# A change to a kernel

A Trainium2 kernel in raw Bass. Each change is traced through the code before it is run; then its result is given, and at the end why.

## The inputs

From the reference program:

~~~python
D_MODEL = 1024
BATCH = 1
SEQ = 2048
DEPTH = 1
DEC_BATCH = 8
DEC_SEQ = 1
PAST_LEN = 2048
PAGE_SIZE = 128
HEAD_DIM = 64
N_HEADS = 8
D_ATT = N_HEADS * HEAD_DIM
D_CONV = D_MODEL - D_ATT
D_MIX = D_ATT + D_CONV
DILATED_CFGS = ((128, 1), (512, 4), (2048, 16))
WIN_MAX = max(w for w, _ in DILATED_CFGS)
ATT_BLK = 128
CONV_W = 31
NUM_BUCKETS = 32
MAX_DISTANCE = WIN_MAX
N_GROUPS = 4
EXPERTS_PER_GROUP = 8
N_EXPERTS = N_GROUPS * EXPERTS_PER_GROUP
TOP_K = 2
D_EXPERT = 512
EXPERT_BLK = 128
EPS = 1e-6
NEG_INF = -1e30
D_IN = 3 * D_ATT + 2 * D_CONV
kernel_name = 'hybrid_dilated_attn_conformer_conv_hmoe_step'
_drawn_inputs = setup_inputs
def setup_inputs(seed: int = 0) -> dict:
    key = jax.random.key(seed)
    ks = jax.random.split(key, 26)
    nrm = lambda k, s, sc: jax.random.normal(k, s, jnp.float32) * sc
    D = D_MODEL
    return {
        'x_prompt': nrm(ks[0], (BATCH, SEQ, D), 1.0),
        'x_sample': nrm(ks[1], (DEC_BATCH, DEC_SEQ, D), 1.0),
        'cache_k': nrm(ks[2], (DEPTH, DEC_BATCH, WIN_MAX, N_HEADS, HEAD_DIM), 1.0),
        'cache_v': nrm(ks[3], (DEPTH, DEC_BATCH, WIN_MAX, N_HEADS, HEAD_DIM), 1.0),
        'state_conv': nrm(ks[4], (DEPTH, DEC_BATCH, CONV_W - 1, D_CONV), 0.5),
        'c_prompt': nrm(ks[5], (BATCH, D), 1.0),
        'c_sample': nrm(ks[6], (DEC_BATCH, D), 1.0),
        'rel_bias': nrm(ks[7], (NUM_BUCKETS, N_HEADS), 0.1),
        'w_ada': nrm(ks[8], (DEPTH, D, 6 * D), 0.5 * D ** -0.5),
        'b_ada': nrm(ks[9], (DEPTH, 6 * D), 0.01),
        'g_norm1': 1.0 + nrm(ks[10], (DEPTH, D), 0.01),
        'w_in': nrm(ks[11], (DEPTH, D, D_IN), D ** -0.5),
        'conv_w': nrm(ks[12], (DEPTH, CONV_W, D_CONV), CONV_W ** -0.5),
        'conv_b': nrm(ks[13], (DEPTH, D_CONV), 0.01),
        'ln_g': 1.0 + nrm(ks[14], (DEPTH, D_CONV), 0.01),
        'ln_b': nrm(ks[15], (DEPTH, D_CONV), 0.01),
        'w_out': nrm(ks[16], (DEPTH, D_MIX, D), D_MIX ** -0.5),
        'g_norm2': 1.0 + nrm(ks[17], (DEPTH, D), 0.01),
        'w_router_group': nrm(ks[18], (DEPTH, D, N_GROUPS), D ** -0.5),
        'b_router_group': nrm(ks[19], (DEPTH, N_GROUPS), 0.01),
        'w_router_expert': nrm(ks[20], (DEPTH, D, N_EXPERTS), D ** -0.5),
        'b_router_expert': nrm(ks[21], (DEPTH, N_EXPERTS), 0.01),
        'w_expert_gate': nrm(ks[22], (DEPTH, N_EXPERTS, D, D_EXPERT), D ** -0.5),
        'w_expert_up': nrm(ks[23], (DEPTH, N_EXPERTS, D, D_EXPERT), D ** -0.5),
        'w_expert_down': nrm(ks[24], (DEPTH, N_EXPERTS, D_EXPERT, D), D_EXPERT ** -0.5),
        'g_final': 1.0 + nrm(ks[25], (D,), 0.01),
    }
def setup_inputs(seed=0):
    import zlib
    import numpy as np
    out = dict(_drawn_inputs(seed))
    spreads = {}
    factors = {'rel_bias': 8.0,
     'b_ada': 3.798,
     'g_norm1': 5.799,
     'conv_b': 8.0,
     'ln_g': 8.0,
     'ln_b': 8.0,
     'g_norm2': 7.69,
     'b_router_group': 8.0,
     'b_router_expert': 15.304,
     'g_final': 32.063}
    for name, (base, spread) in spreads.items():
        noise = np.random.default_rng([zlib.crc32(name.encode()), seed]).standard_normal(out[name].shape)
        drawn = base * np.exp(spread * noise) if base else spread * noise
        out[name] = jnp.asarray(drawn.astype(out[name].dtype))
    for name, factor in factors.items():
        out[name] = (out[name] * factor).astype(out[name].dtype)
    return out
~~~

## The kernel

This version passes the check below. Parts that the changes do not touch are left out, as marked.

~~~python
from contextlib import ExitStack
import math
import numpy as np
import concourse.bass as bass
import concourse.mybir as mybir
from concourse.alu_op_type import AluOpType as ALU
F32 = mybir.dt.float32
F32R = mybir.dt.float32r
I32 = mybir.dt.int32
U32 = mybir.dt.uint32
ACT = mybir.ActivationFunctionType
AX = mybir.AxisListType
ds = bass.ds
P = 128
SEQ = 2048
DEC = 8
D = 1024
KD = D // P
HEADS = 8
DH = 64
DATT = HEADS * DH
DCONV = D - DATT
KC = DCONV // P
# ... lines 24 to 40 left out
MAXBLK = NEXP + (2 * ROWS) // P + 1
ADA_RING = 3
SMALL_ROWS = 32
# ... lines 44 to 46 left out
MOD_FIRST = 2 * D // 512
def t5_bucket(dist):
    n = np.maximum(np.asarray(dist), 0)
    half = BUCKETS // 2
# ... lines 51 to 53 left out
def constant_columns():
# ... lines 55 to 86 left out
    dec = np.zeros((P, 3 * P + 3))
# ... lines 88 to 99 left out
    at, cols = {}, []
    n = 0
    for name, a in parts.items():
        at[name] = (n, a.shape[1])
        cols.append(np.asarray(a, np.float32))
        n += a.shape[1]
    return at, np.ascontiguousarray(np.concatenate(cols, axis=1))
def decoder_step(nc, t, const_at, stop_after=99):
    with ExitStack() as whole:
        def persistent(name, shape, dt=F32):
            return whole.enter_context(nc.sbuf_tensor(name, shape, dt))
        K = persistent("K", [P, const_at["band"][0]])
        def const(name, rows=P):
            n, w = const_at[name]
            return K[0:rows, n:n + w]
        scratch = {
            "mod": nc.dram_tensor("mod_rows", [DEC + 1, 6 * D], F32).ap(),
            "q": nc.dram_tensor("q_rows", [SEQ, DATT], F32).ap(),
            "conv": nc.dram_tensor("conv_cols", [DCONV, SEQ], F32).ap(),
            "dec": nc.dram_tensor("decode_rows", [4, DEC, DATT], F32).ap(),
            "vec": nc.dram_tensor("band_vectors", [HEADS, 3 * VEC], F32).ap(),
            "band": nc.dram_tensor("band_rows", [3, P, HEADS, VEC], F32).ap(),
            "num": nc.dram_tensor("branch_rows", [3, SEQ, DATT], F32).ap(),
            "stat": nc.dram_tensor("branch_stats", [3, SEQ, 2 * HEADS], F32).ap(),
            "new": nc.dram_tensor("newest_scores", [2, DEC * HEADS], F32).ap(),
            "mix": nc.dram_tensor("decode_mix", [DEC, D], F32).ap(),
            "x2": nc.dram_tensor("x2_rows", [ROWS, D], F32).ap(),
            "h2": nc.dram_tensor("h2_rows", [ROWS, D], F32).ap(),
            "slot": nc.dram_tensor("slot_tokens", [NEXP * CAP, 1], I32).ap(),
            "y": nc.dram_tensor("expert_rows", [MAXBLK * P, D], F32).ap(),
        }
        state = {
            "decbias": persistent("decbias", [DEC * HEADS, 3 * P + 3]),
            "ct": persistent("CT", [P, KD, 32]),
        }
        with ExitStack() as both:
            lasting = stage_semaphores(nc, both)
            state["cache_out"] = [lasting("cache_k_out"), lasting("cache_v_out")]
            for name, width in (("arena", KC * SPAN + 4 * 512), ("tapw", KC * (TAPS + 1) + 8)):
                state[name] = both.enter_context(nc.sbuf_tensor(name, [P, width], F32))
            setup_and_projection(nc, t, scratch, const, K, const_at, state)
            state["dec_q"] = state["arena"][:, 0:DEC * DATT].rearrange("p (b c) -> p b c", b=DEC)
# ... lines 142 to 149 stand in the diff
                decode_mixers(nc, t, scratch, const, const_at, state)
        late = whole.enter_context(ExitStack())
        if stop_after >= 4:
            state["wide"] = persistent("WIDE", [P, KD * D])
            lasting = stage_semaphores(nc, late)
            state["first_in"] = [[lasting(f"{x}_w_in{half}") for half in range(2)] for x in ("gate", "up")]
# ... lines 156 to 158 left out
            state["count"] = persistent("count", [P, NEXP])
            state["blocks"] = persistent("blocks", [P, 6 * TABLE], I32)
# ... lines 161 to 175 left out
    def sem(name):
        mine.append(nc.alloc_semaphore(name))
        return mine[-1]
# ... lines 179 to 187 left out
    first = max(s for s in starts if s <= tile)
    later = [s for s in starts if s > tile]
    return first, (later[0] if later else TILES) - 1
def setup_and_projection(nc, t, dr, const, K, const_at, state):
    FIRST = MOD_FIRST
    CT = state["ct"]
# ... lines 194 to 197 left out
    with ExitStack() as ctx:
        def sb(name, shape, dt=F32):
            return ctx.enter_context(nc.sbuf_tensor(name, shape, dt))
        def ps(name, shape):
            return ctx.enter_context(nc.psum_tensor(name, shape, F32))
        sem = stage_semaphores(nc, ctx)
        WH, WL = (sb(x, [P, CHUNKS, KD, 512], F32R) for x in ("WIN_H", "WIN_L"))
        X, H, GS, SIG = sb("X", [P, D]), sb("H", [P, D]), sb("GS", [P, 2 * D]), sb("SIG", [P, DCONV])
        HTH, HTL = (sb(x, [P, KD, P], F32R) for x in ("HTH", "HTL"))
        ARENA, TAPW, RB = state["arena"], state["tapw"], sb("RB", [P, HEADS])
# ... lines 208 to 216 left out
        BA = SIG[:].rearrange("p (n c) -> p n c", n=FIRST)
        VE = [H[0:HEADS, 0:VEC], H[0:HEADS, VEC:2 * VEC], H[32:32 + HEADS, 0:VEC]]
        MO = BA
# ... lines 220 to 228 left out
        TP, PJ, GT = ps("TP1", [P, KD, P]), ps("PJ", [P, CHUNKS, 512]), ps("GT", [P, KC, P])
        MP = [PJ[:, FIRST, 0:P], GT[:, 0]]
        DP = [GT[:, n] for n in range(KC)] + [TP[:, 0]]
        ident_in, c_in, rb_in, band_in, b_in, g_in, taps_in = (sem(f"{x}_in") for x in ("ident", "c", "rb", "band", "ada_b", "g1", "taps"))
# ... lines 233 to 241 left out
        picked, gain_ready, shift_ready, taps_psum, taps_ready, hi_ready, lo_ready = (sem("row_picked"), sem("gain_ready"), sem("shift_ready"), sem("taps_psum"), sem("taps_ready"),
# ... lines 243 to 247 left out
        conv_step, conv_out = sem("conv_step"), sem("conv_out")
# ... lines 249 to 251 left out
        cache = t["cache_k"], t["cache_v"]
# ... lines 253 to 690 left out
def prompt_attention(nc, t, dr, const, state):
    SEGMENT = 4
    STEPS = 3 * SEGMENT
    BLOCKS = 4 * STEPS
    HH = HEADS // 2
    def branch(g):
        return g // (4 * SEGMENT)
    def place(g):
        return ((0, g), (g // 4 - SEGMENT, g % 4), (g - 2 * 4 * SEGMENT, 0))[branch(g)]
    def keys(g):
# ... lines 701 to 703 left out
    class Round:
        def __init__(self, s, q, first):
            self.q, self.at = q, 4 * first + q
            self.fixed = isinstance(s, int)
            self.step, self.first = s, first
        def count(self, back, each=1, more=0):
            if self.fixed:
                return each * (self.at - back) + more
            return self.step * (4 * each) + (each * (self.q - back) + more)
        def among(self, wide, back, each, more):
            g = self.at - back
            def before(x):
                return wide_before(x) if wide else x - wide_before(x)
            if self.fixed:
# ... lines 718 to 726 stand in the diff
            else:
                with engine.Fori(first, last + 1) as s:
                    for q in range(4):
                        body(Round(s, q, first))
    def wait(engine, signal, value):
        if not (isinstance(value, int) and value <= 0):
            engine.wait_ge(signal, value)
    with ExitStack() as ctx:
        def sb(name, shape, dt=F32):
            return ctx.enter_context(nc.sbuf_tensor(name, shape, dt))
# ... lines 737 to 743 stand in the diff
        SBX = [sb(f"SBX{h}", [P, HH, 2 * P]) for h in range(2)]
        PR = [sb(f"PR{h}", [P, HH, 2 * P]) for h in range(2)]
# ... lines 746 to 750 left out
        O = [sb(f"O{n}", [P, DATT]) for n in range(2)]
# ... lines 752 to 755 left out
        q_in, k_in, v_in = ([sem(f"{x}_in{n}") for n in range(slots)] for x, slots in (("q", 2), ("k", 2), ("v", 4)))
# ... lines 757 to 759 left out
                                                                                     sem("wide_last"), sem("narrow_taken"))
        pv_done, ot_taken, o_turned, o_taken = sem("pv_done"), sem("ot_taken"), sem("o_turned"), sem("o_taken")
# ... lines 762 to 767 stand in the diff
        columns = [(window(c, TILES - 1)[0] * P, (TILES - window(c, TILES - 1)[0]) * P) for c in range(KC)]
        place_of = [KC * SPAN + sum(w for _, w in columns[0:c]) for c in range(KC + 1)]
        SUMS = [arena[:, place_of[c]:place_of[c] + columns[c][1]] for c in range(KC)]
        by_width = sorted(range(KC), key=lambda c: columns[c][1])
        PAIRS = ((by_width[3], by_width[0]), (by_width[2], by_width[1]))
        CONV = TAPS + 1
        def convolved_by(g):
            return 12 + sum(4 if keys(x) == 2 else 2 for x in range(g))
        def at_bank(h):
            return h % 2 * (HH // 2) + h // 2
        def load_bias(engine, b):
# ... lines 779 to 787 left out
        with nc.Block() as block:
            @block.sync
            def _(sp):
                def views(s, q, seg):
                    if isinstance(s, int):
                        r, n1 = place(4 * s + q)
# ... lines 794 to 838 left out
                for q in range(4):
                    g = Round(STEPS - 1, q, STEPS - 1)
                    r = g.at - 8 * SEGMENT
                    sp.wait_ge(nm_ready, g.count(0, 2, 2))
                    sp.wait_ge(exp_done, g.count(0, 2, 2))
                    sp.dma_start(dilated(dr["stat"][2], DILATIONS[2], r, 0, P), ML[q][:]).then_inc(last_ml_out, 16)
                    sp.wait_ge(o_taken, g.count(0, 1, 1))
# ... lines 846 to 850 left out
            def _(pool):
                def store(g, b, r, first):
                    q = g.q
                    pool.wait_ge(nm_ready, g.count(0, 2, 2))
                    pool.wait_ge(exp_done, g.count(0, 2, 2))
# ... lines 856 to 873 stand in the diff
                    pool.wait_ge(o_out[n], 16 * (BLOCKS // 2 - 2))
                pool.wait_ge(conv_out, 16 * KC)
# ... lines 876 to 878 left out
            def _(dve):
                def convolve(first, last):
                    for x in range(first, min(last, KC * CONV)):
                        n, j = x // (2 * CONV), x // 2 % CONV
                        c, w = PAIRS[n][x % 2], columns[PAIRS[n][x % 2]][1]
                        odd_at = place_of[KC] + (columns[PAIRS[n][0]][1] if x % 2 else 0)
# ... lines 885 to 887 left out
                        elif j == 1:
                            wait(dve, conv_step, 2 * CONV * n)
                            ins = nc.vector.tensor_scalar(odd, ext[:, c, 1:1 + w], taps[:, c, 1:2], None, ALU.mult)
                        elif j < TAPS:
                            out = (even, odd)[j % 2]
                            dve.wait_ge(conv_step, x - 3)
                            ins = nc.vector.scalar_tensor_tensor(out=out, in0=ext[:, c, j:j + w], scalar=taps[:, c, j:j + 1], in1=out, op0=ALU.mult, op1=ALU.add)
                        else:
                            dve.wait_ge(conv_step, x - 1)
# ... lines 897 to 902 stand in the diff
                    wait(dve, ml_out[g.q], 16 * g.first if g.fixed else g.step * 16)
                    for hh in range(2):
                        dve.wait_ge(s_done, g.count(0, 2, hh + 1))
                        wait(dve, exp_done, g.count(1, 2, hh + 1))
# ... lines 907 to 909 left out
                        for h in range(HH):
                            head = hh * HH + h
                            bias = BIAS[b][:, head, 2 * P - wide:] if b < 2 else BIAS[b][:, head]
                            nc.vector.tensor_tensor_reduce(SBX[hh][:, h, 0:wide], SP_[hh][:, at_bank(h), 0:wide], bias, 1.0, -3e38, ALU.add, ALU.max,
                                                           ml[:, head:head + 1]).then_inc(mx_done, 1)
                        dve.wait_ge(mx_done, g.count(0, 8, hh * 4 + 4))
# ... lines 916 to 925 left out
                def take_columns(g, back):
                    dve.wait_ge(pv_done, g.count(back, 1, 1))
                    nc.vector.tensor_copy(OTS[:], OT[:]).then_inc(ot_taken, 1)
                def round_(g):
                    maxima(g)
# ... lines 931 to 936 stand in the diff
                        dve.wait_ge(bias_in[1], 16)
                        dve.wait_ge(bias_in[2], 16)
                for s in range(STEPS):
                    for q in range(4):
                        round_(Round(s, q, s))
                last = Round(STEPS - 1, 3, STEPS - 1)
# ... lines 943 to 945 left out
            def _(act):
                def take_qk(g, back):
                    act.wait_ge(q_turned, g.count(back, 1, 1))
                    nc.scalar.copy(QT[(g.q - back) % 2][:], XP[:]).then_inc(qt_ready, 1)
                    act.wait_ge(k_turned, g.count(back, 1, 1))
# ... lines 951 to 966 left out
                def exponentials(g):
                    w = keys(g.at) * P
                    for hh in range(2):
                        act.wait_ge(nm_ready, g.count(0, 2, hh + 1))
                        if g.at or not g.fixed:
                            if keys(g.at - 1) == 2:
# ... lines 973 to 979 left out
                        ins.then_inc(exp_done, 1)
                def ahead(g):
# ... lines 982 to 997 stand in the diff
                                act.dma_start(dst[:, :, n], window).then_inc(come, 16)
                def round_(g):
                    start = g.fixed and g.at < 2
                    if not (g.fixed and g.at == BLOCKS - 1):
# ... lines 1002 to 1008 left out
                        ahead(g.at)
# ... lines 1010 to 1016 stand in the diff
                take_rows(last, 0)
            @block.tensor
            def _(pe):
# ... lines 1020 to 1089 left out
                def round_(g):
# ... lines 1091 to 1135 left out
                pe.wait_ge(o_taken, last.count(2, 1, 1))
# ... lines 1137 to 1142 left out
                pe.wait_ge(o_taken, last.count(1, 1, 1))
                turn_o(last, 0)
def decode_mixers(nc, t, dr, const, const_at, state):
# ... lines 1146 to 1153 stand in the diff
        def ps(name, shape):
# ... lines 1155 to 1165 stand in the diff
        CVN, BS, MV, VE, RS, TH = sb("CVN", [DEC, DCONV]), sb("BSD", [DEC, 6]), sb("MVD", [DEC, 2]), sb("VED", [DEC, 1]), sb("RSD", [DEC, 1]), sb("THD", [DEC, DCONV])
        MIX = sb("MIXD", [DEC, D])
# ... lines 1168 to 1177 stand in the diff
        OD = [ps(f"OD{g}", [P, DATT]) for g in range(2)]
        SMALL = ps("SMALLD", [BH, HEADS])
# ... lines 1180 to 1186 stand in the diff
        taps_ready, cstep, conv_sum, var_ready, rs_ready, th_ready, mix_ready, mix_out, state_out = (
            sem("taps_mul"), sem("cstep"), sem("conv_sum"), sem("var_ready"), sem("rs_ready"), sem("th_ready"), sem("mix_ready"), sem("mix_out"), sem("state_out"))
        with nc.Block() as block:
            @block.sync
            def _(sp):
                w = t["w_ada"][0].rearrange("(k p) n -> p k n", p=P)
                def weights(x):
# ... lines 1194 to 1208 stand in the diff
                sp.wait_ge(mix_out, 16)
# ... lines 1210 to 1221 stand in the diff
                pool.tensor_tensor(RS[:], VE[:], const("neghalf", DEC), ALU.pow).then_inc(rs_ready, 1)
            @block.scalar
            def _(act):
                def take_modulation(chunks):
# ... lines 1226 to 1253 stand in the diff
                    act.dma_start(out[q], MO[q * 32:q * 32 + DEC + 1]).then_inc(mod_out, 16)
# ... lines 1255 to 1291 stand in the diff
                nc.vector.tensor_tensor(SS[:, 0:KEYS], STP[:].rearrange("p n k -> p (n k)"), state["decbias"][:, 0:KEYS], ALU.add).then_inc(step, 1)
                dve.wait_ge(step, 2)
# ... lines 1294 to 1299 stand in the diff
                dve.wait_ge(exp_ready, 1)
                nc.vector.reciprocal(RD[:], LD[:]).then_inc(step, 1)
# ... lines 1302 to 1304 left out
                nc.vector.tensor_reduce(P0[:], SS[:, KEYS:], AX.X, ALU.add).then_inc(step, 1)
                dve.wait_ge(step, 6)
                nc.vector.tensor_scalar(P0X[:], const("ofhead", BH), P0[:], None, ALU.mult).then_inc(p0_spread, 1)
                dve.wait_ge(p_turned, 1)
                nc.vector.tensor_copy(PTD[:], PTP[:]).then_inc(ptd_ready, 1)
                dve.wait_ge(cstep, 2)
                dve.wait_ge(conv_sum, 1)
                nc.vector.tensor_tensor(CVN[:], CP[:], CVN[:], ALU.add).then_inc(cstep, 1)
# ... lines 1313 to 1326 left out
                for g in range(2):
                    dve.wait_ge(od_done, g + 1)
                    nc.vector.tensor_tensor(OM[:, g], OD[g][:], OWN[:], ALU.mult).then_inc(om_ready, 1)
                dve.wait_ge(th_ready, 1)
                nc.vector.scalar_tensor_tensor(out=MIX[:, DATT:], in0=TH[:], scalar=1.0, in1=CVN[:], op0=ALU.add, op1=ALU.mult).then_inc(mix_ready, 1)
                dve.wait_ge(step, 7)
                dve.wait_ge(at_done, 1)
                nc.vector.tensor_tensor(MIX[:, 0:DATT], A0[:], AT[:], ALU.add).then_inc(mix_ready, 1)
            @block.tensor
            def _(pe):
                def modulation(chunks):
                    for n in chunks:
                        if n > 1:
                            pe.wait_ge(mod_ready, n - 1)
                        for half in range(2):
                            x = 2 * n + half
# ... lines 1343 to 1376 stand in the diff
                    for n in range(3):
# ... lines 1378 to 1388 stand in the diff
            body(i)
        with engine.Fori(3, TILES - 2) as i:
            body(i)
        for i in range(TILES - 2, ALLT + 3):
            body(i)
    def there(tile, last=TILES):
        return not isinstance(tile, int) or 0 <= tile <= last
    def wait(engine, signal, value):
        if not (isinstance(value, int) and value <= 0):
            engine.wait_ge(signal, value)
# ... lines 1399 to 1402 left out
    with ExitStack() as ctx:
        def sb(name, shape, dt=F32):
            return ctx.enter_context(nc.sbuf_tensor(name, shape, dt))
        def ps(name, shape):
            return ctx.enter_context(nc.psum_tensor(name, shape, F32))
        sem = stage_semaphores(nc, ctx)
        NR = GROUPS + NEXP
# ... lines 1410 to 1413 left out
        NB, ST, CC, X = sb("NB", [P, 3, DATT]), sb("STAT", [P, 3, 2 * HEADS]), sb("CC", [P, KC, P]), sb("X3", [P, D])
# ... lines 1415 to 1433 left out
        SUMS = [sb(f"SUMS{n}", [P, 2, 2 * NEXP]) for n in range(2)]
# ... lines 1435 to 1438 left out
        CP, TPS, HPS, OP, SMALL = ps("CP3", [P, KC, P]), ps("TPS3", [P, KD, P]), ps("HPS3", [P, KD, P]), ps("OP3", [P, D]), ps("SMALL", [P, NR + 2 * NEXP])
# ... lines 1440 to 1453 left out
        DECT = TILES
        with nc.Block() as block:
            @block.sync
            def _(sp):
# ... lines 1458 to 1466 left out
                def first_expert(name, n):
                    sp.wait_ge(w_lo_ready, KD)
                    w = t[name][0].rearrange("e (k p) f -> e p k f", p=P)[0]
                    dst = state["wide"][:].rearrange("p (n k f) -> p n k f", n=2, f=DEXP)[:, n]
                    for half in range(2):
                        ks = slice(half * KD // 2, half * KD // 2 + KD // 2)
                        sp.dma_start(dst[:, ks], w[:, ks]).then_inc(state["first_in"][n][half], 16)
                def round_(i):
# ... lines 1475 to 1551 left out
                def place(i, rows):
                    wait(pool, slot_out, i * 32)
                    pool.sem_inc(placing, 1)
                    pool.tensor_copy(TOK[:], state["token"][:, ds(i, 1)]).then_inc(tok_ready, 1)
                    pool.wait_ge(slot_ready, i + 1)
                    pool.sem_inc(placing, 1)
                    pool.tensor_copy(SLOTP[:], SLOT[:]).then_inc(slot_copied, 1)
                    pool.tensor_copy(column("rank", i), R2[:, None, :]).then_inc(rank_kept, 1)
                    pool.wait_ge(tok_ready, i + 1)
                    pool.wait_ge(slot_copied, i + 1)
                    pool.sem_inc(placing, 1)
                    for n in range(2):
                        pool.indirect_dma_start(dr["slot"], bass.IndirectOffsetOnAxis(ap=SLOTP[0:rows, n:n + 1], axis=0),
                                                TOK[0:rows], None).then_inc(slot_out, 16)
# ... lines 1566 to 1804 left out
                    then(nc.vector.tensor_copy(state["blocks"][:, 0:NEXP + 1], HEADS_[:]))
                    then(nc.vector.tensor_scalar(state["blocks"][:, 5 * TABLE:5 * TABLE + NEXP + 1], HEADS_[:], float(NEXP - 1), None, ALU.min))
# ... lines 1807 to 1859 left out
                nc.vector.tensor_copy(state["count"][:], NP_[:]).then_inc(count_ready, 1)
# ... lines 1861 to 1927 left out
                    nc.tensor.matmul(RP[:], const("before", rows), A[0:rows], start=True, stop=False)
                    nc.tensor.matmul(RP[:], const("ones"), CNT[:], start=False, stop=True).then_inc(rank_done, 1)
# ... lines 1930 to 1948 left out
                nc.tensor.matmul(NP_[:], const("ones"), CNT[:], start=True, stop=True).then_inc(count_psum, 1)
# ... lines 1950 to 1952 left out
        def sb(name, shape, dt=F32):
            return ctx.enter_context(nc.sbuf_tensor(name, shape, dt))
        def ps(name, shape):
            return ctx.enter_context(nc.psum_tensor(name, shape, F32))
        sem = stage_semaphores(nc, ctx)
# ... lines 1958 to 2012 left out
        come = (w1_in, w3_in, w2_in)
# ... lines 2014 to 2045 left out
                def place(value, rows):
                    return nc.s_assert_within(pool.snap(value), 0, NEXP * CAP - rows,
                                              skip_runtime_bounds_check_because="an expert's blocks stay inside its CAP slots")
# ... lines 2049 to 2345 left out
        def sb(name, shape, dt=F32):
            return ctx.enter_context(nc.sbuf_tensor(name, shape, dt))
        def ps(name, shape):
            return ctx.enter_context(nc.psum_tensor(name, shape, F32))
        sem = stage_semaphores(nc, ctx)
        DECT = TILES
        ORDER = [0, 1, 2, DECT] + list(range(3, TILES))
        DEEP, OUTS, SUMS = 4, 3, 3
# ... lines 2354 to 2356 left out
        X, x_in = sb("X6", [P, ALLT - EARLY, D]), [sem(f"x_in6_{p}") for p in range(ALLT - EARLY)]
# ... lines 2358 to 2377 left out
                def store(n):
                    sp.wait_ge(out_ready, n + 1)
                    dst = t["y_sample"] if ORDER[n] == DECT else t["y_prompt"][ORDER[n] * P:ORDER[n] * P + P]
                    sp.dma_start(dst, OUT[0:rows_of(n), n % OUTS]).then_inc(out_out[n % OUTS], 16)
# ... lines 2382 to 2506 left out
~~~

## The check

Each version is built for the chip and then run in the instruction-level simulator with its race detector on. The run must end, and the outputs must be finite and agree with the reference within bounds. A version can fail by a data race, a semaphore race, a deadlock, NaN or inf, wrong values, a read of memory that it has not written, or a refusal by the build. The simulator fills memory that was never written with NaN and refuses most reads of bytes that still belong to an earlier tile. The race detector takes semaphore waits and drains, with what follows from them, as order. Queue order serves between TensorE's matmuls and transposes, except in the row-tile case below; on another engine it does not order a compute instruction's write after an earlier compute instruction's read, whatever the distance. It also counts as data races, when nothing orders them, two engines on one PSUM bank and 32-partition quadrant, reads included; two matmuls from different row tiles of one tiling mode into one bank and quadrant; and two Pool instructions in which different Q7 cores both read or both write the same 16 partitions, the cores being counted from each operand's start partition. A wait on an engine's compute instruction covers its earlier compute instructions. Most reads of SBUF or PSUM bytes last written under another tensor's name are refused, padding included.

## Change 1, to the kernel above

~~~diff
--- before.py
+++ after.py
@@ -142,8 +142,13 @@
             for name, shape in (("dec_k", [P, DEC, 3, DATT]), ("dec_v", [P, DEC, 3, DATT])):
                 state[name] = both.enter_context(nc.sbuf_tensor(name, shape, F32))
             state["dec_in"] = [lasting(f"dec_{x}_in") for x in "qkv"]
-            state["ada"] = both.enter_context(nc.sbuf_tensor("WAD", [P, ADA_RING, KD // 2, 512], F32))
-            state["ada_in"] = [lasting(f"dec_ada_in{n}") for n in range(ADA_RING)]
+            state["dec_sums"] = both.enter_context(nc.sbuf_tensor("SC", [P, 3, DEC * HEADS], F32))
+            own = both.enter_context(nc.sbuf_tensor("WAD", [P, ADA_RING, KD // 2, 512], F32))
+            half = KD // 2 * 512
+            state["ada"] = [own[:, n] for n in range(ADA_RING)]
+            for place, count in ((state["arena"][:], 2), (state["dec_k"][:].rearrange("p b n c -> p (b n c)"), DEC * 3 * DATT // half)):
+                state["ada"] += [place[:, n * half:(n + 1) * half].rearrange("p (k n) -> p k n", n=512) for n in range(count)]
+            state["ada_in"] = [lasting(f"dec_ada_in{n}") for n in range(len(state["ada"]))]
             if stop_after >= 2:
                 prompt_attention(nc, t, scratch, const, state)
             if stop_after >= 3:
@@ -718,9 +723,9 @@
                 return each * before(g) + more
             slope = before(g + 4) - before(g)
             return self.step * (slope * each) + (each * (before(g) - slope * self.first) + more)
-    def rounds(engine, body):
+    def rounds(engine, body, spans=((0, 0), (1, 2), (3, 3), (4, 7), (8, 8), (9, 10), (11, 11))):
         s = 0
-        for first, last in ((0, 0), (1, 2), (3, 3), (4, 7), (8, 8), (9, 10), (11, 11)):
+        for first, last in spans:
             if first == last:
                 for q in range(4):
                     body(Round(first, q, first))
@@ -737,7 +742,7 @@
         def ps(name, shape):
             return ctx.enter_context(nc.psum_tensor(name, shape, F32))
         sem = stage_semaphores(nc, ctx)
-        BIAS = [state["ada"][:, b].rearrange("p k (n x) -> p (k n) x", x=2 * P) for b in range(2)] + [sb("BIAS2", [P, HEADS, P])[:]]
+        BIAS = [state["ada"][b].rearrange("p k (n x) -> p (k n) x", x=2 * P) for b in range(2)] + [sb("BIAS2", [P, HEADS, P])[:]]
         QN, KN, VN = ([sb(f"{x}{n}", [P, DATT]) for n in range(slots)] for x, slots in (("QN", 2), ("KN", 2), ("VN", 4)))
         QT = [sb(f"QT{n}", [P, HH, P]) for n in range(2)]
         KT = sb("KT", [P, HH, 4, P])
@@ -762,6 +767,10 @@
         o_out, ml_out = ([sem(f"{x}_out{n}") for n in range(slots)] for x, slots in (("o", 2), ("ml", 4)))
         last_o_out, last_ml_out = [sem(f"last_o_out{n}") for n in range(2)], sem("last_ml_out")
         loading = sem("loading")
+        CK, QB, SC = state["dec_k"], state["dec_q"], state["dec_sums"]
+        DPR = [state["ada"][2].rearrange("p k n -> p (k n)")[:, n * 3 * DATT // 2:(n + 1) * 3 * DATT // 2].rearrange("p (n c) -> p n c", n=3) for n in range(2)]
+        dec_products, dec_summed = sem("dec_products"), sem("dec_summed")
+        FIRST_PRODUCT, FIRST_SUM = 17, 21
         conv_step, conv_out = sem("last_conv_step"), sem("last_conv_out")
         arena, taps = state["arena"], state["tapw"][:, 0:KC * (TAPS + 1)].rearrange("p (c j) -> p c j", c=KC)
         ext = arena[:, 0:KC * SPAN].rearrange("p (c t) -> p c t", c=KC)
@@ -856,18 +865,23 @@
                     pool.dma_start(dilated(dr["stat"][b], DILATIONS[b], r, first, P), ML[q][:]).then_inc(ml_out[q], 16)
                     pool.wait_ge(o_taken, g.count(0, 1, 1))
                     pool.dma_start(dilated(dr["num"][b], DILATIONS[b], r, first, P), O[q % 2][:]).then_inc(o_out[q % 2], 16)
-                with pool.Fori(0, SEGMENT) as s:
-                    for q in range(4):
-                        store(Round(s, q, 0), 0, 0, pool.snap(s * (4 * P) + q * P))
-                with pool.Fori(SEGMENT, 2 * SEGMENT) as s:
-                    for q in range(4):
-                        store(Round(s, q, SEGMENT), 1, pool.snap(s - SEGMENT), q * P)
-                pool.wait_ge(conv_step, KC * CONV)
-                for c in range(KC):
-                    pool.dma_start(dr["conv"][c * P:(c + 1) * P, columns[c][0]:], SUMS[c]).then_inc(conv_out, 16)
-                with pool.Fori(2 * SEGMENT, 3 * SEGMENT - 1) as s:
-                    for q in range(4):
-                        store(Round(s, q, 2 * SEGMENT), 2, pool.snap(s * 4 + (q - 8 * SEGMENT)), 0)
+                def decode_product(m):
+                    b, cols = m // 2, slice(m % 2 * DATT // 2, (m % 2 + 1) * DATT // 2)
+                    if m == 0:
+                        pool.wait_ge(state["dec_in"][0], 16)
+                        pool.wait_ge(state["dec_in"][1], 48)
+                    if m > 1:
+                        pool.wait_ge(dec_summed, m - 1)
+                    pool.tensor_tensor(DPR[m % 2][:], CK[:, b, :, cols], QB[:, b, None, cols].to_broadcast([P, 3, DATT // 2]), ALU.mult).then_inc(dec_products, 1)
+                for at in range(BLOCKS - 4):
+                    r, n1 = place(at)
+                    store(Round(at // 4, at % 4, at // 4), branch(at), r, n1 * P)
+                    if at == 13:
+                        pool.wait_ge(conv_step, KC * CONV)
+                        for c in range(KC):
+                            pool.dma_start(dr["conv"][c * P:(c + 1) * P, columns[c][0]:], SUMS[c]).then_inc(conv_out, 16)
+                    if FIRST_PRODUCT <= at < FIRST_PRODUCT + 2 * DEC:
+                        decode_product(at - FIRST_PRODUCT)
                 for n in range(4):
                     pool.wait_ge(ml_out[n], 16 * (BLOCKS // 4 - 1))
                 for n in range(2):
@@ -897,6 +911,10 @@
                             ins = nc.vector.tensor_tensor(even, even, odd, ALU.add)
                         ins.then_inc(conv_step, 1)
                 convolve(0, convolved_by(0))
+                def decode_sum(m):
+                    at = m * HEADS // 2
+                    dve.wait_ge(dec_products, m + 1)
+                    nc.vector.tensor_reduce(SC[:, :, at:at + HEADS // 2], DPR[m % 2][:].rearrange("p n (h e) -> p n h e", e=DH), AX.X, ALU.add).then_inc(dec_summed, 1)
                 def maxima(g):
                     b, wide = branch(g.at), keys(g.at) * P
                     ml = ML[g.q]
@@ -931,6 +949,8 @@
                     if g.at:
                         take_probs(g, 1)
                     convolve(convolved_by(g.at), convolved_by(g.at + 1))
+                    if FIRST_SUM <= g.at < FIRST_SUM + 2 * DEC:
+                        decode_sum(g.at - FIRST_SUM)
                     if g.at:
                         take_columns(g, 1)
                     if g.at == 4 * SEGMENT - 1:
@@ -982,16 +1002,19 @@
                     dq_in, dk_in, dv_in = state["dec_in"]
                     if g in (1, 2):
                         load_bias(act, g)
-                    for x, at in enumerate((33, 35, 14)):
+                    if g == 17:
+                        act.wait_ge(conv_out, 16 * KC)
+                        act.dma_start(state["dec_q"], dr["dec"][0:1].to_broadcast([P, DEC, DATT])).then_inc(dq_in, 16)
+                    for x, at, products in ((5, 28, 4), (6, 29, 6), (7, 31, 8), (0, 33, 0), (8, 34, 12), (1, 35, 0),
+                                            (9, 37, 14), (10, 38, 16), (2, 39, 16), (3, 41, 16), (4, 43, 16)):
                         if g == at:
                             if x < 2:
                                 act.wait_ge(mx_done, 8 * (x + 1) * 4 * SEGMENT)
+                            if products:
+                                act.wait_ge(dec_summed if x == 2 else dec_products, products)
                             col, ks = (MOD_FIRST + x // 2) * 512, slice(x % 2 * KD // 2, (x % 2 + 1) * KD // 2)
-                            act.dma_start(state["ada"][:, x], t["w_ada"][0].rearrange("(k p) n -> p k n", p=P)[:, ks, col:col + 512]).then_inc(state["ada_in"][x], 16)
-                    if g == 46:
-                        act.wait_ge(conv_out, 16 * KC)
-                        act.dma_start(state["dec_q"], dr["dec"][0:1].to_broadcast([P, DEC, DATT])).then_inc(dq_in, 16)
-                    for blocks, cache, dst, come in (((3, 13, 15), t["cache_k"], state["dec_k"], dk_in), ((32, 34, 44), t["cache_v"], state["dec_v"], dv_in)):
+                            act.dma_start(state["ada"][x], t["w_ada"][0].rearrange("(k p) n -> p k n", p=P)[:, ks, col:col + 512]).then_inc(state["ada_in"][x], 16)
+                    for blocks, cache, dst, come in (((3, 12, 13), t["cache_k"], state["dec_k"], dk_in), ((15, 18, 30), t["cache_v"], state["dec_v"], dv_in)):
                         for n, dil in enumerate(DILATIONS):
                             if g == blocks[n]:
                                 window = cache[:, (WIN - P * dil) * DATT:].rearrange("b (p x) -> p b x", p=P)[:, :, 0:DATT]
@@ -1010,7 +1033,7 @@
                 load_bias(act, 0)
                 first = Round(0, 0, 0)
                 take_qk(first, 0)
-                rounds(act, round_)
+                rounds(act, round_, ((0, 0), (1, 2), (3, 3), (4, 4), (5, 6), (7, 7), (8, 8), (9, 9), (10, 10), (11, 11)))
                 last = Round(STEPS - 1, 3, STEPS - 1)
                 take_probs(last, 0)
                 take_rows(last, 1)
@@ -1146,8 +1169,7 @@
     TS = TAPS - 1
     KEYS = 3 * P
     BH = DEC * HEADS
-    CK, CV, QB = state["dec_k"], state["dec_v"], state["dec_q"]
-    dq_in, dk_in, dv_in = state["dec_in"]
+    CV, SC, dv_in = state["dec_v"], state["dec_sums"], state["dec_in"][2]
     with ExitStack() as ctx:
         def sb(name, shape, dt=F32):
             return ctx.enter_context(nc.sbuf_tensor(name, shape, dt))
@@ -1155,11 +1177,10 @@
             return ctx.enter_context(nc.psum_tensor(name, shape, F32))
         sem = stage_semaphores(nc, ctx)
         R = sb("DROWS", [DEC, 4, DATT])
-        TMP, TMPP, SC = sb("TMP", [P, 3, DATT]), sb("TMPP", [P, 3, DATT]), sb("SC", [P, 3, BH])
         QK0, S0, S0X, N0 = sb("QK0", [DEC, DATT]), sb("S0D", [DEC, HEADS]), sb("S0X", [DEC, DEC, HEADS]), sb("N0", [BH, 1])
         SS, PE_, MXD, NMD, LD, RD = sb("SS", [BH, KEYS + 3]), sb("PE_", [BH, KEYS + 3]), sb("MXD", [BH, 1]), sb("NMD", [BH, 1]), sb("LD", [BH, 1]), sb("RD", [BH, 1])
         P0, P0X, P8 = sb("P0", [BH, 1]), sb("P0X", [BH, HEADS]), sb("P8", [DEC, HEADS])
-        PTD, OM = sb("PTD", [P, 3, BH]), TMP[:, 0:2]
+        PTD, OM = sb("PTD", [P, 3, BH]), sb("OMD", [P, 2, DATT])
         A0 = sb("A0", [DEC, DATT])
         ST, CWR = sb("ST", [4 * TS, 2, DCONV]), sb("CWR", [4 * TS, DCONV])
         WL, CB, LG, LB = sb("WL", [DEC, DCONV]), sb("CB", [DEC, DCONV]), sb("LGD", [DEC, DCONV]), sb("LBD", [DEC, DCONV])
@@ -1168,10 +1189,9 @@
         OWN = sb("OWN", [P, DATT])
         own_in = sem("own_in")
         NCH = 6 * D // 512 - MOD_FIRST
-        RINGS = ADA_RING
-        WA, BA, MO = state["ada"], sb("BAD", [1, 2, 512]), sb("MOD_", [P, NCH, P])
-        ada_in, b_in = state["ada_in"], [sem(f"dec_ada_b_in{p}") for p in range(2)]
-        BY_POOL = (1, 3, 5)
+        WA, BA, MO = state["ada"], sb("BAD", [1, NCH, 512]), sb("MOD_", [P, NCH, P])
+        RINGS = len(WA)
+        ada_in, b_in = state["ada_in"], sem("dec_ada_b_in")
         w_used, mod_in_psum, mod_ready, mod_out = sem("dec_ada_used"), sem("dec_mod_in_psum"), sem("dec_mod_ready"), sem("dec_mod_out")
         CT = state["ct"]
         STP, PTP, CP = ps("STP", [BH, 3, P]), ps("PTP", [P, 3, BH]), ps("CP", [DEC, DCONV])
@@ -1180,7 +1200,7 @@
         N0P, P8P, AT = SMALL[:, 0:1], SMALL[0:DEC], CP
         MP = [ps(f"MPD{p}", [P, P]) for p in range(2)]
         rows_in, conv_in = sem("rows_in"), sem("conv_in")
-        even_mul, even_red, odd_mul, odd_red, s_turned = sem("even_mul"), sem("even_red"), sem("odd_mul"), sem("odd_red"), sem("s_turned")
+        s_turned = sem("s_turned")
         new_step, new_spread, new_psum, new_there = sem("new_step"), sem("new_spread"), sem("new_psum"), sem("new_there")
         step, exp_ready, p0_spread, p8_psum, p8_ready = sem("softmax_step"), sem("dexp_ready"), sem("p0_spread"), sem("p8_psum"), sem("p8_ready")
         p_ready, p_turned, ptd_ready, od_done, om_ready, at_done = sem("p_ready"), sem("p_turned"), sem("ptd_ready"), sem("od_done"), sem("om_ready"), sem("at_done")
@@ -1194,15 +1214,12 @@
                     n, half = divmod(x, 2)
                     col = (MOD_FIRST + n) * 512
                     sp.wait_ge(w_used, x + 1 - RINGS)
-                    sp.dma_start(WA[:, x % RINGS], w[:, half * KD // 2:(half + 1) * KD // 2, col:col + 512]).then_inc(ada_in[x % RINGS], 16)
-                for n in range(2):
-                    sp.dma_start(BA[:, n], t["b_ada"][0:1, (MOD_FIRST + n) * 512:(MOD_FIRST + n + 1) * 512]).then_inc(b_in[n], 16)
+                    sp.dma_start(WA[x % RINGS], w[:, half * KD // 2:(half + 1) * KD // 2, col:col + 512]).then_inc(ada_in[x % RINGS], 16)
                 sp.dma_start(R[:], dr["dec"].rearrange("n b c -> b n c")).then_inc(rows_in, 16)
-                for x in range(RINGS, 2 * RINGS):
-                    weights(x)
+                sp.dma_start(BA[:].rearrange("p n c -> p (n c)"), t["b_ada"][0:1, MOD_FIRST * 512:]).then_inc(b_in, 16)
                 at, width = const_at["ownhead"]
                 sp.dma_start(OWN[:], t["constants"][:, at:at + width]).then_inc(own_in, 16)
-                for x in range(2 * RINGS, 2 * NCH):
+                for x in range(RINGS, 2 * NCH):
                     weights(x)
                 sp.dma_start(t["new_conv_sample"][:, 0:(TS - 1) * DCONV], t["state_conv"][:, DCONV:]).then_inc(state_out, 16)
                 sp.dma_start(t["new_conv_sample"][:, (TS - 1) * DCONV:], dr["dec"][3]).then_inc(state_out, 16)
@@ -1210,12 +1227,6 @@
                 sp.wait_ge(state_out, 32)
             @block.gpsimd
             def _(pool):
-                pool.wait_ge(dq_in, 16)
-                pool.wait_ge(dk_in, 48)
-                for n, b in enumerate(BY_POOL):
-                    if n:
-                        pool.wait_ge(odd_red, n)
-                    pool.tensor_tensor(TMPP[:], CK[:, b], QB[:, b, None, :].to_broadcast([P, 3, DATT]), ALU.mult).then_inc(odd_mul, 1)
                 pool.wait_ge(var_ready, 1)
                 pool.tensor_tensor(VE[:], MV[:, 1:2], const("eps", DEC), ALU.add).then_inc(rs_ready, 1)
                 pool.wait_ge(rs_ready, 1)
@@ -1226,28 +1237,26 @@
                     for n in chunks:
                         act.wait_ge(mod_in_psum, n + 1)
                         nc.scalar.copy(MO[:, n], MP[n % 2][:]).then_inc(mod_ready, 1)
-                        if n + 2 < NCH:
-                            col = (MOD_FIRST + n + 2) * 512
-                            act.dma_start(BA[:, n % 2], t["b_ada"][0:1, col:col + 512]).then_inc(b_in[n % 2], 16)
                 act.dma_start(ST[:], t["state_conv"].rearrange("b (w c) -> (b w) c", w=TS).rearrange("(n r) c -> r n c", n=2)).then_inc(conv_in, 16)
                 for b in range(4):
                     act.dma_start(CWR[b * TS:(b + 1) * TS, :], t["conv_w"][0, 0:TS, :]).then_inc(conv_in, 16)
                 for dst, src in ((WL, t["conv_w"][0, TS:TAPS, :]), (CB, t["conv_b"]), (LG, t["ln_g"]), (LB, t["ln_b"])):
                     act.dma_start(dst[:], src.to_broadcast([DEC, DCONV])).then_inc(conv_in, 16)
-                take_modulation(range(3))
+                take_modulation(range(2))
                 act.wait_ge(new_psum, 1)
                 nc.scalar.copy(N0[:], N0P).then_inc(new_there, 1)
-                take_modulation(range(3, 6))
                 act.wait_ge(step, 4)
                 nc.scalar.activation(PE_[:], SS[:], ACT.Exp, bias=NMD[:], scale=1.0, accum_out=LD[:]).then_inc(exp_ready, 1)
-                take_modulation(range(6, 7))
+                take_modulation(range(2, 4))
                 act.wait_ge(p8_psum, 1)
                 nc.scalar.copy(P8[:], P8P).then_inc(p8_ready, 1)
+                take_modulation(range(4, 5))
                 act.wait_ge(cstep, 7)
                 nc.scalar.activation(TH[:], CVN[:], ACT.Tanh, scale=0.5).then_inc(th_ready, 1)
+                take_modulation(range(5, 6))
                 act.wait_ge(mix_ready, 2)
                 act.dma_start(dr["mix"], MIX[:]).then_inc(mix_out, 16)
-                take_modulation(range(7, NCH))
+                take_modulation(range(6, NCH))
                 act.wait_ge(mod_ready, NCH)
                 for q in range(4):
                     out = dr["mod"][:, MOD_FIRST * 512:].rearrange("r (n q c) -> q r n c", q=4, c=P)
@@ -1255,37 +1264,13 @@
                 act.wait_ge(mod_out, 64)
             @block.vector
             def _(dve):
-                dve.wait_ge(dq_in, 16)
-                dve.wait_ge(dk_in, 48)
-                def reduced(b, tmp, done):
-                    nc.vector.tensor_reduce(SC[:, :, b * HEADS:(b + 1) * HEADS], tmp[:].rearrange("p n (h e) -> p n h e", e=DH), AX.X, ALU.add).then_inc(done, 1)
-                own = [b for b in range(DEC) if b not in BY_POOL]
-                def own_scores(n):
-                    if n:
-                        dve.wait_ge(even_red, n)
-                    nc.vector.tensor_tensor(TMP[:], CK[:, own[n]], QB[:, own[n], None, :].to_broadcast([P, 3, DATT]), ALU.mult).then_inc(even_mul, 1)
-                    dve.wait_ge(even_mul, n + 1)
-                    reduced(own[n], TMP, even_red)
-                def pool_scores(n):
-                    dve.wait_ge(odd_mul, n + 1)
-                    reduced(BY_POOL[n], TMPP, odd_red)
-                own_scores(0)
                 dve.wait_ge(rows_in, 16)
                 nc.vector.tensor_tensor(QK0[:], R[:, 0], R[:, 1], ALU.mult).then_inc(new_step, 1)
-                pool_scores(0)
                 dve.wait_ge(new_step, 1)
                 nc.vector.tensor_reduce(S0[:], QK0[:].rearrange("b (h e) -> b h e", e=DH), AX.X, ALU.add).then_inc(new_step, 1)
                 dve.wait_ge(new_step, 2)
                 nc.vector.tensor_tensor(S0X[:], const("samebatch", DEC).rearrange("b (a h) -> b a h", h=HEADS), S0[:, None, :].to_broadcast([DEC, DEC, HEADS]),
                                         ALU.mult).then_inc(new_spread, 1)
-                own_scores(1)
-                dve.wait_ge(conv_in, 16 * 9)
-                nc.vector.tensor_tensor(ST[:], ST[:], CWR[:, None, :].to_broadcast([4 * TS, 2, DCONV]), ALU.mult).then_inc(taps_ready, 1)
-                pool_scores(1)
-                own_scores(2)
-                own_scores(3)
-                pool_scores(2)
-                own_scores(4)
                 dve.wait_ge(new_there, 1)
                 nc.vector.tensor_scalar(SS[:, KEYS:], state["decbias"][:, KEYS:], N0[:], None, ALU.add).then_inc(step, 1)
                 dve.wait_ge(s_turned, 1)
@@ -1294,6 +1279,8 @@
                 nc.vector.tensor_reduce(MXD[:], SS[:], AX.X, ALU.max).then_inc(step, 1)
                 dve.wait_ge(step, 3)
                 nc.vector.tensor_scalar(NMD[:], MXD[:], -1.0, None, ALU.mult).then_inc(step, 1)
+                dve.wait_ge(conv_in, 16 * 9)
+                nc.vector.tensor_tensor(ST[:], ST[:], CWR[:, None, :].to_broadcast([4 * TS, 2, DCONV]), ALU.mult).then_inc(taps_ready, 1)
                 nc.vector.tensor_tensor(WL[:], WL[:], R[:, 3], ALU.mult).then_inc(cstep, 1)
                 dve.wait_ge(cstep, 1)
                 nc.vector.tensor_tensor(CVN[:], WL[:], CB[:], ALU.add).then_inc(cstep, 1)
@@ -1343,34 +1330,31 @@
                             pe.wait_ge(ada_in[x % RINGS], x // RINGS * 16 + 16)
                             for k in range(KD // 2):
                                 for q in range(4):
-                                    mm = nc.tensor.matmul(MP[n % 2][q * 32:q * 32 + 32], CT[:, half * KD // 2 + k], WA[:, x % RINGS, k, q * P:q * P + P],
+                                    mm = nc.tensor.matmul(MP[n % 2][q * 32:q * 32 + 32], CT[:, half * KD // 2 + k], WA[x % RINGS][:, k, q * P:q * P + P],
                                                           start=half == 0 and k == 0, stop=False)
                             mm.then_inc(w_used, 1)
-                        pe.wait_ge(b_in[n % 2], n // 2 * 16 + 16)
+                        pe.wait_ge(b_in, 16)
                         for q in range(4):
-                            mm = nc.tensor.matmul(MP[n % 2][q * 32:q * 32 + 32], const("ones", 1)[:, 0:32], BA[:, n % 2, q * P:q * P + P], start=False, stop=True)
+                            mm = nc.tensor.matmul(MP[n % 2][q * 32:q * 32 + 32], const("ones", 1)[:, 0:32], BA[:, n, q * P:q * P + P], start=False, stop=True)
                         mm.then_inc(mod_in_psum, 1)
-                modulation(range(3))
-                pe.wait_ge(new_spread, 1)
-                nc.tensor.matmul(N0P, S0X[:].rearrange("b a h -> b (a h)"), const("ones", DEC)[:, 0:1], start=True, stop=True).then_inc(new_psum, 1)
-                modulation(range(3, 4))
-                pe.wait_ge(taps_ready, 1)
-                for n in range(2):
-                    mm = nc.tensor.matmul(CP[:], const("tapsum", 4 * TS)[:, n * DEC:(n + 1) * DEC], ST[:, n], start=n == 0, stop=n == 1)
-                mm.then_inc(conv_sum, 1)
-                modulation(range(4, 6))
-                pe.wait_ge(even_red, DEC - len(BY_POOL))
-                pe.wait_ge(odd_red, len(BY_POOL))
                 for n in range(3):
                     mm = nc.tensor.transpose(STP[:, n], SC[:, n], const("ident"))
                 mm.then_inc(s_turned, 1)
-                modulation(range(6, 7))
+                modulation(range(2))
+                pe.wait_ge(new_spread, 1)
+                nc.tensor.matmul(N0P, S0X[:].rearrange("b a h -> b (a h)"), const("ones", DEC)[:, 0:1], start=True, stop=True).then_inc(new_psum, 1)
+                modulation(range(2, 3))
                 pe.wait_ge(p_ready, 1)
                 for n in range(3):
                     mm = nc.tensor.transpose(PTP[:, n], SS[:, n * P:(n + 1) * P], const("ident")[0:BH, 0:BH])
                 mm.then_inc(p_turned, 1)
                 pe.wait_ge(p0_spread, 1)
                 nc.tensor.matmul(P8P, const("ofbatch", BH), P0X[:], start=True, stop=True).then_inc(p8_psum, 1)
+                pe.wait_ge(taps_ready, 1)
+                for n in range(2):
+                    mm = nc.tensor.matmul(CP[:], const("tapsum", 4 * TS)[:, n * DEC:(n + 1) * DEC], ST[:, n], start=n == 0, stop=n == 1)
+                mm.then_inc(conv_sum, 1)
+                modulation(range(3, 4))
                 pe.wait_ge(ptd_ready, 1)
                 pe.wait_ge(dv_in, 48)
                 for g in range(2):
@@ -1378,11 +1362,12 @@
                         for q in range(4):
                             mm = nc.tensor.matmul(OD[g][q * 32:q * 32 + 32], PTD[:, n, g * 32:g * 32 + 32], CV[:, g * 4 + q, n], start=n == 0, stop=n == 2)
                     mm.then_inc(od_done, 1)
+                modulation(range(4, 6))
                 for g in range(2):
                     pe.wait_ge(om_ready, g + 1)
                     mm = nc.tensor.matmul(AT[:], const("batchsel")[:, g * DEC:(g + 1) * DEC], OM[:, g], start=g == 0, stop=g == 1)
                 mm.then_inc(at_done, 1)
-                modulation(range(7, NCH))
+                modulation(range(6, NCH))
 def output_projection_and_routing(nc, t, dr, const, const_at, state):
     def rounds(engine, body):
         for i in range(-1, 3):
~~~

### Trace

1. The hunks in order.
- Top level: SC becomes `state["dec_sums"]` [P,3,64]. `state["ada"]` becomes a list: 3 WAD slots, 2 slots of arena, and 12288/2048 = 6 slots of dec_k, so 11 slots and 11 `ada_in` semaphores.
- `rounds`: takes a `spans` argument.
- BIAS: reads list entries 0 and 1.
- Attention names: DPR halves in slot 2, `dec_products`, `dec_summed`, FIRST_PRODUCT 17, FIRST_SUM 21.
- Pool: stores unrolled over 44 blocks, the conv stores moved to after block 13, products added at blocks 17 to 32.
- DVE: `decode_sum` added at blocks 21 to 36.
- ScalarE `ahead`: dec_q load moved from 46 to 17, eleven weight loads, cache loads at new blocks, new spans.
- `decode_mixers`: scores removed, BAD [1,8,512], OMD its own tensor, one `b_in`, reordered work on PE, ScalarE and DVE.

2. Slots against dec_k. A batch takes 3*512 = 1536 floats and a slot 2048. Slot 5 is floats 0..2047, batches 0 and 1, so it needs 4 products. Slot 6 ends at 4096, batch 2: 6. Slot 7 ends at 6144, batch 3: 8. Slot 8 ends at 8192, batch 5: 12. Slot 9 ends at 10240, batch 6: 14. Slot 10 ends at batch 7: 16. The tuple `(5, 28, 4), (6, 29, 6), (7, 31, 8), ... (8, 34, 12), ... (9, 37, 14), (10, 38, 16)` carries those numbers. Slots 3 and 4 overwrite dec_q after 16 products, and slot 2 overwrites DPR after 16 sums. All eleven overwrites are covered.

3. DPR. Each half starts at n*768 and is 768 floats long, and 1536 of slot 2's 2048 floats are used. Product 0 writes half 0 and product 1 half 1. Product 2 waits for `dec_summed` 1, product 15 for 14. Sum m waits for `dec_products` m+1. The reuse of each half is ordered in both directions.

4. Decode ring. NCH = 12 - 4 = 8, so x runs 0..15. Loads 0..10 come from attention, 11..15 from SP into slots 0..4, with `w_used` 1..5. PE asks `ada_in[x % 11]` for 16, then 32 for x = 11..15. Column and half formulas agree on both sides. MP[n % 2] is reused behind `mod_ready` n-1. These counts hold.

5. Pool's store loop. For at = 0..15 `place` gives (0, at) and first = at*128, the old s*512 + q*128. For 16..31 it gives (at//4 - 4, at % 4). For 32..43 it gives (at - 32, 0). Addresses are the old ones, and 44 blocks match 11 steps of 4 blocks.

6. The conv stores now stand at `if at == 13:` with `pool.wait_ge(conv_step, KC * CONV)`. What value is asked? KC = 512/128 = 4. CONV = TAPS + 1; TAPS sits in left-out lines, but state_conv has 30 rows and is rearranged with w=TS = TAPS - 1, so TAPS = 31, CONV = 32 and the value is 128. When does DVE reach 128?

7. DVE issues `convolve(0, convolved_by(0))`, then `convolve(convolved_by(g.at), convolved_by(g.at + 1))` per round, one `ins.then_inc(conv_step, 1)` per x. `convolved_by(g)` is 12 plus at most 4 per earlier block, and the diff leaves it alone. After round 0 the count is at most 16; after round 13 at most 12 + 14*4 = 68. Even at 4 for every block, 128 takes 29 rounds. With one key block at the start of each residue (keys' body is left out; this is its likely meaning), convolved_by(31) = 12 + 62 + 42 + 10 = 126 and convolved_by(32) = 130. That is round 31, matching the old place of the wait after block 31.

8. So Pool stands still after storing block 13 until DVE has finished at least round 28. Can DVE get there without stores 14 and later? `maxima` has `wait(dve, ml_out[g.q], 16 * g.first if g.fixed else g.step * 16)`. DVE's rounds are `Round(s, q, s)`, all fixed.
- Round 14: q = 2, first = 3, asks ml_out[2] >= 48; blocks 2, 6, 10 gave 48. Passes.
- Round 16: q = 0, first = 4, asks 64; blocks 0, 4, 8, 12 gave 64. Passes.
- Round 17: q = 1, asks 64; blocks 1, 5, 9, 13 gave 64. Passes if reached.
- Round 18: q = 2, asks 64; only 48 are there, because block 14's statistics store lies behind Pool's wait.

DVE stops at round 18 at the latest, with conv_step at most 12 + 18*4 = 84. Pool needs 128. Nothing else increments `conv_step` in the printed lines, and nothing but the `store` calls feeds ml_out for these blocks.

9. Is there relief through another engine? SP's printed tail stores only the last four blocks, into `last_ml_out`. ScalarE is a second closure: at g == 17 it issues `act.wait_ge(conv_out, 16 * KC)`, while conv_out is incremented only after Pool's wait. ScalarE does the exponentials and some of the copies out of PSUM, and maxima for later rounds wait for `exp_done`. Stopped at block 17, it holds DVE within a round or two, far short of round 28. Each wait alone closes a cycle.

10. ScalarE's spans. Static steps are 0, 3, 4, 7, 8, 9, 10, 11, and loops cover 1-2 and 5-6. Special blocks 1 to 3, 12, 13, 15, 17, 18, 28 to 31 and those in 33 to 43 lie in steps 0, 3, 4, 7, 8, 9, 10; none lies in a looped step, so no load is lost.

11. Space. The decode stage loses TMP and TMPP (12288 bytes) and gains OMD (4096) and 12288 for BAD, with SC moved outward: a net 4096. Attention gains 768. SPAN and the width of K are left out, so the total cannot be formed. Semaphores grow by about 10 in attention, and that total is hidden too.

12. Decode reorder. `step` reaches 1 after N0, and N0 depends on `new_spread`, which DVE issues earlier; PE's transposes of SC need no wait in the block because the DVE sums belong to the earlier block. `taps_ready` now follows step 4, and PE waits for it after `p0_spread`; DVE passes it without needing PE's later work. No cycle appears here.

13. Weighing. The Pool wait for 128 after block 13 cannot be met on any schedule, since DVE's count is at most 84 when it lacks block 14's store; the ScalarE wait at 17 depends on it too. Hidden space or semaphore totals are the only earlier risk, and nothing printed shows an overflow. The forecast is that the run stops with Pool, ScalarE and DVE waiting on each other during attention.

Verdict before the run: it deadlocks (chance of passing: 3 in 100).

### Result

The version deadlocked.

~~~text
DeadlockException: Deadlock detected!
simulate(): machine quiescent with 5 timeline(s) still parked — deadlock:
  Core 0: DVE waits for PL, PL waits for DVE.
  The program has branches, so an instruction said to be still to come may never run.
  Core 0: DVE is stuck at I-6082 (EventSemaphore, just before kernel.py:927): ml_out2 (Sem150) is 48 and must be >= 64. PL I-5293 (DMACopy, kernel.py:865) would add 16, but comes 5 instructions after I-5287, where PL is stuck; 7 more instructions would add to it.
  Core 0: PL is stuck at I-5287 (DMACopy, kernel.py:882): last_conv_step (Sem158) is 80 and must be >= 128. DVE I-6104 (TensorScalarPtr, kernel.py:908) would add 1, but comes 24 instructions after I-6082, where DVE is stuck; 47 more instructions would add to it.
  Core 0: PE is stuck at I-9036 (EventSemaphore, just before kernel.py:1082): qt_ready (Sem131) is 19 and must be >= 20. ACT I-7348 (TensorCopy, kernel.py:969) would add 1, but comes 1 instruction after I-7346, where ACT is stuck; 24 more instructions would add to it.
  Core 0: SP is stuck at I-4979 (EventSemaphore, just before kernel.py:820): q_turned (Sem129) is 20 and must be >= 21. PE I-8923 (Matmult, kernel.py:1050) adds 1 on each pass of its loop, and PE is stuck in that loop at I-9036; 13 more instructions would add to it.
  Core 0: ACT is stuck at I-7346 (DMACopy, kernel.py:1007): last_conv_out (Sem159) is 0 and must be >= 64. PL I-5287 (DMACopy, kernel.py:882) would add 16, but PL is stuck at it; 3 more instructions would add to it.
~~~

## Trying a fix

Steps 6 to 9 found this: `ml_out2` 48 of 64 is block 14's missing store, `last_conv_step` 80 of 128 is Pool's wait, `last_conv_out` 0 is ScalarE's. Moving the stores back would delay `dec_q`, so `convolved_by` must reach 128 by round 13.

~~~diff
--- before.py
+++ after.py
@@ -782,5 +782,5 @@
         CONV = TAPS + 1
         def convolved_by(g):
-            return 12 + sum(4 if keys(x) == 2 else 2 for x in range(g))
+            return 12 + 9 * g
         def at_bank(h):
             return h % 2 * (HH // 2) + h // 2
~~~

`convolved_by(13)` becomes 12 + 117 = 129, so DVE passes 128 in round 12, before it needs any store behind Pool's wait and before ScalarE's block 17. Each convolution step keeps its own `conv_step` wait, and `min` clamps the range. No space or semaphore is added. The risk is a fault in the decode products or the reordered decode stage, which the first run never reached; the printed counts there hold. Chance of passing: 77 in 100.

The patched version passed the check.

The run confirms the cure (not run on a chip); no run separated `9` from other rates, and the even spread over later rounds is given up. Corrections: "`convolved_by` must reach 128 by round 13": finishing in round 17 would also do, since the first wait on a missing store stands in round 18. "passes 128": `min` stops it there. "Each convolution step keeps its own `conv_step` wait": `2 * CONV * n` is 0 at `n` = 0, and `wait` emits nothing. Moving `if at == 13:` later with the `dec_q` schedule is the other place.

## Why change 1 failed

The rule comes from the message and the code: a wait whose increments lie behind itself never ends. Before the change, Pool asked for the same count only after block 31's store, and ScalarE waited for `conv_out` only at block 46, so the convolution's slow pace did no harm. A chip would hang too; the Trainium skill's page on debugging hangs lists unsatisfiable semaphore waits as a cause (not run).

The trace in hindsight. The forecast was right. Steps 6 to 8 decided it, and their bound of 84 is consistent with the reported 80. Step 9's second closure, ScalarE at block 17, also appears in the message, and the patched version removes it as well. Step 7's totals of 126 and 130 rest on the left-out body of `keys`; the 80 fits narrow blocks 0 and 16. Step 6 inferred `TAPS` from shapes, and the reported 128 agrees with it. Since the program was built and the patched version passed, step 11's doubt about space and semaphore totals is settled, and step 12's reading of the decode reorder held.

To carry over. When a wait is moved earlier in an engine's unrolled stream, count how far the producing engine can get on only the increments issued before that wait, and repeat the count for every other engine that waits on what follows it.
